# A change to a kernel

A Trainium2 kernel in raw Bass. Each change is traced through the code before it is run; then its result is given, and at the end why.

## The inputs

From the reference program:

~~~python
D_MODEL = 1024
BATCH = 1
SEQ = 512
DEPTH = 2
HEAD_DIM = 64
N_ATTN_HEADS = 8
N_IDX_HEADS = 4
IDX_DIM = 64
TOPK_MAX = 256
POOL_WINDOWS = (2, 4, 8, 16)
N_POOL_GROUPS = 4
POOL_GROUP_DIM = 64
N_MEM_HEADS = 4
N_MEM = 256
D_FF = 2816
Q_BLOCK = 128
EPS = 1e-6
ATTN_W = N_ATTN_HEADS * HEAD_DIM
POOL_W = N_POOL_GROUPS * POOL_GROUP_DIM
MEM_W = N_MEM_HEADS * HEAD_DIM
D_MIX = ATTN_W + POOL_W + MEM_W
IN_SIZES = (ATTN_W, ATTN_W, ATTN_W, N_IDX_HEADS * IDX_DIM, IDX_DIM, N_IDX_HEADS, POOL_W, MEM_W)
IN_OFFSETS = tuple(sum(IN_SIZES[:i + 1]) for i in range(len(IN_SIZES) - 1))
D_IN = sum(IN_SIZES)
kernel_name = "hybrid_dsa_pool_memory_macaron"
_drawn_inputs = setup_inputs
def setup_inputs(seed: int = 0) -> dict:
    key = jax.random.key(seed)
    ks = jax.random.split(key, 24)
    f32 = jnp.float32
    def nrm(k, shape, fan_in):
        return jax.random.normal(k, shape, f32) * (fan_in ** -0.5)
    def gain(k, shape):
        return 1.0 + 0.02 * jax.random.normal(k, shape, f32)
    return {
        "x": jax.random.normal(ks[0], (BATCH, SEQ, D_MODEL), f32),
        "mem": jax.random.normal(ks[1], (BATCH, N_MEM, D_MODEL), f32),
        "ffn1_norm": gain(ks[2], (DEPTH, D_MODEL)),
        "ffn1_gate": nrm(ks[3], (DEPTH, D_MODEL, D_FF), D_MODEL),
        "ffn1_up": nrm(ks[4], (DEPTH, D_MODEL, D_FF), D_MODEL),
        "ffn1_down": nrm(ks[5], (DEPTH, D_FF, D_MODEL), D_FF),
        "mix_norm": gain(ks[6], (DEPTH, D_MODEL)),
        "mem_norm": gain(ks[7], (DEPTH, D_MODEL)),
        "w_in": nrm(ks[8], (DEPTH, D_MODEL, D_IN), D_MODEL),
        "q_norm": gain(ks[9], (DEPTH, HEAD_DIM)),
        "k_norm": gain(ks[10], (DEPTH, HEAD_DIM)),
        "w_pool": nrm(ks[11], (DEPTH, N_POOL_GROUPS, POOL_GROUP_DIM, POOL_GROUP_DIM), POOL_GROUP_DIM),
        "pool_scale": gain(ks[12], (DEPTH, POOL_W)),
        "w_mem_kv": nrm(ks[13], (DEPTH, D_MODEL, 2 * MEM_W), D_MODEL),
        "mq_norm": gain(ks[14], (DEPTH, HEAD_DIM)),
        "mk_norm": gain(ks[15], (DEPTH, HEAD_DIM)),
        "w_out": nrm(ks[16], (DEPTH, D_MIX, D_MODEL), D_MIX),
        "ffn2_norm": gain(ks[17], (DEPTH, D_MODEL)),
        "ffn2_gate": nrm(ks[18], (DEPTH, D_MODEL, D_FF), D_MODEL),
        "ffn2_up": nrm(ks[19], (DEPTH, D_MODEL, D_FF), D_MODEL),
        "ffn2_down": nrm(ks[20], (DEPTH, D_FF, D_MODEL), D_FF),
    }
def setup_inputs(seed=0):
    import zlib
    import numpy as np
    out = dict(_drawn_inputs(seed))
    spreads = {}
    factors = {'ffn1_norm': 3.304,
     'mix_norm': 2.688,
     'mem_norm': 8.0,
     'q_norm': 8.0,
     'k_norm': 8.0,
     'pool_scale': 4.439,
     'mq_norm': 8.0,
     'mk_norm': 8.0,
     'ffn2_norm': 4.679}
    for name, (base, spread) in spreads.items():
        noise = np.random.default_rng([zlib.crc32(name.encode()), seed]).standard_normal(out[name].shape)
        drawn = base * np.exp(spread * noise) if base else spread * noise
        out[name] = __import__('jax').numpy.asarray(drawn.astype(out[name].dtype))
    for name, factor in factors.items():
        out[name] = (out[name] * factor).astype(out[name].dtype)
    return out
~~~

## The kernel

This version passes the check below. Parts that the changes do not touch are left out, as marked.

~~~python
import concourse.bass as bass
from concourse import mybir
P = 128
D = 1024
T = 512
LAYERS = 2
HD = 64
HEADS = 8
IDX_HEADS = 4
MEM_HEADS = 4
MEM = 256
FF = 2816
# ... lines 13 to 15 left out
DC = D // P
TT = T // P
MT = MEM // P
FC = FF // P
SLOT = DC * P
RING = 4
# ... lines 22 to 29 left out
FFN_BASE = (0, _at)
# ... lines 31 to 33 left out
G_Q, G_K, G_MQ, G_MK, G_POOL = (4 * DC + i for i in range(5))
PARAMS = 4 * DC + 4 + 2
ZT = HEADS // 2 * 2 + MEM_HEADS // 2
NORMED = ZT + MEM_HEADS // 2
NROW = 2 * NORMED
C_ID = 0
C_ONES = C_ID + P
# ... lines 41 to 48 stand in the diff
X_PARTS = 4
NEG = -1e30
TAKEN = -3e38
ROUNDS = TOPK // 8
ROUNDS_PER_STEP = 4
# ... lines 54 to 64 stand in the diff
    base = -(-nc.sbuf_base // 64) * 64
    tile_b = T * 4
    def place(name, cols, at, dt=f32, parts=P):
        return nc.alloc_sbuf_tensor_at(name, [parts, cols], dt, offset=at)
    cursor = [base]
    def new(name, cols, dt=f32, parts=P):
        at = cursor[0]
        cursor[0] += -(-cols * 4 // 64) * 64
        return place(name, cols, at, dt, parts)
    x = new("x", DC * T)
    h_at = cursor[0]
    h_hi = new("h_hi", DC * T, f32r)
    h_lo = new("h_lo", DC * T, f32r)
# ... lines 78 to 80 left out
    a_hi_at = cursor[0]
    a_hi = new("a_hi", FC * T, f32r)
    a_lo_at = cursor[0]
    a_lo = new("a_lo", FC * T, f32r)
    r = new("r", T)
    t1 = new("t1", 2 * T)
    t2 = new("t2", 2 * T)
    const = new("const", CONSTS)
    par = new("par", LAYERS * PARAMS)
    wpool = new("wpool", 2 * P)
# ... lines 91 to 96 stand in the diff
    m_lo = a_lo[:, 8 * T:8 * T + DC * MEM]
    z = place("z", ZT * T, a_hi_at + 12 * tile_b)
    mem = place("mem", DC * MEM, a_hi_at)
    u = place("u", 2 * (PAD + T), a_hi_at + 4 * tile_b)
    wa = place("wa", PAD + T, a_hi_at + 4 * tile_b + 2 * (PAD + T) * 4)
    iq = place("iq", 2 * T, a_lo_at)
# ... lines 103 to 109 stand in the diff
    score_at = [0, 0, 2 * P, 5 * P]
    score = place("score", 9 * P, a_lo_at + 18 * tile_b)
    small = a_lo_at + 21 * tile_b
    rmem = place("rmem", MEM, small)
    rowmax, negmax, rowsum, rinv = (
# ... lines 115 to 122 stand in the diff
    def con(at, n=1, parts=P):
        return const[0:parts, at:at + n]
    def sem(name):
        return nc.alloc_semaphore(name)
# ... lines 127 to 131 left out
    params_loaded = sem("params_loaded")
    consts_loaded = sem("consts_loaded")
    x_loaded = [sem(f"x_loaded{q}") for q in range(X_PARTS)]
# ... lines 135 to 151 left out
    proj_ready = sem("proj_ready")
# ... lines 153 to 162 left out
    mcols_ready = sem("mcols_ready")
# ... lines 164 to 167 left out
    acc_score = sem("acc_score")
    bias_ready = sem("bias_ready")
    zsq_ready = sem("zsq_ready")
# ... lines 171 to 176 stand in the diff
    pool_done = sem("pool_done")
    ypool_hi = sem("ypool_hi")
    ypool_lo = sem("ypool_lo")
    logit_done = sem("logit_done")
# ... lines 181 to 191 stand in the diff
    pool_chain = sem("pool_chain")
    ACC = 7
    ACC_BASE = (0, FC * ACC, FC * ACC + 8 * ACC)
    ACC_LAYER = ACC * (2 * FC + 8)
    def unit(n):
        i, h = divmod(n, UNITS_PER_TILE)
        is_mem = h >= HEADS
        return i, (h - HEADS if is_mem else h), is_mem, (MT if is_mem else i + 1)
    def group_end(g):
# ... lines 201 to 206 stand in the diff
        eng.sem_inc(passed, 1)
    with nc.Block() as block:
        @block.sync
        def _(sp):
            def load(n, pos, first=False):
                if not first:
# ... lines 213 to 219 stand in the diff
            load(3, 3, first=True)
            with sp.Fori(1, LAYERS * SLOTS // RING + 1) as i:
                for pos in range(RING):
                    load(i * RING + pos, pos)
            for pos in range(RING):
                sp.wait_ge(w_loaded[pos], 16 * (LAYERS * SLOTS // RING + 1))
            for j in range(DC):
                sp.wait_ge(x_new, 3 * DC * LAYERS + j + 1)
                sp.dma_start(out[:, j * T:(j + 1) * T], chunk(x, j)).then_inc(out_stored, 16)
            sp.wait_ge(out_stored, 16 * DC)
        @block.gpsimd
        def _(pool):
            G = nc.gpsimd
            steps = [0]
            def rest(l, n):
                pos = n[1] % RING
                s = slice(pos * SLOT, (pos + 1) * SLOT)
                pool.wait_ge(w_hi_done, l * SLOTS + n[0] + (n[1] + 1))
                G.tensor_tensor(out=w_lo[:, s], in0=raw[:, s], in1=w_hi[:, s].bitcast(f32),
                                op=ALU.subtract).then_inc(w_ready, 1)
            def step(l, ins):
                steps[0] += 1
                ins.then_inc(pool_chain, 1)
                pool.wait_ge(pool_chain, l * POOL_CHAIN + steps[0])
            def pooling(l):
                wait_apart(pool, proj_ready, (l + 1) * 17)
                for t in (u[:, 0:PAD], u[:, PAD + T:2 * PAD + T], wa[:, 0:PAD]):
                    G.memset(t, 0.0)
                step(l, G.memset(wb[:, 0:PAD], 0.0))
                for i in range(2):
                    ui = u[:, i * (PAD + T):(i + 1) * (PAD + T)]
                    def shifted_sum(p0, dst, src, by):
                        step(l, G.tensor_tensor(out=dst[p0:P, PAD:PAD + T], in0=src[p0:P, PAD:PAD + T],
                                                in1=src[p0:P, PAD - by:PAD + T - by], op=ALU.add))
                    shifted_sum(0, wa, ui, 1)
                    if i == 0:
                        shifted_sum(HD, wb, wa, 2)
                    else:
                        shifted_sum(0, wb, wa, 2)
                        shifted_sum(0, wa, wb, 4)
                        shifted_sum(HD, wb, wa, 8)
                    for half, w in enumerate((wa, wb)):
                        p = slice(half * HD, (half + 1) * HD)
                        G.tensor_tensor(out=w[p, PAD:PAD + 16], in0=w[p, PAD:PAD + 16],
                                        in1=const[p, C_INV + 16 * i:C_INV + 16 * (i + 1)], op=ALU.mult)
                        step(l, G.tensor_scalar(w[p, PAD + 16:PAD + T], w[p, PAD + 16:PAD + T],
                                                const[p, C_INVW + i:C_INVW + i + 1], None, ALU.mult))
                        step(l, G.tensor_tensor(out=ui[p, PAD:PAD + T], in0=w[p, PAD:PAD + T],
                                                in1=ui[p, PAD:PAD + T], op=ALU.subtract))
                    pool.sem_inc(pooled_ready, 1)
            ahead = MIX_BASE["out"] + RING
            with pool.Fori(0, LAYERS) as l:
                with pool.Fori(0, ahead // RING) as i:
                    for pos in range(RING):
# ... lines 274 to 280 stand in the diff
                    rest(l, (0, n))
                with pool.Fori(0, (SLOTS - first) // RING) as i:
                    for pos in range(RING):
# ... lines 284 to 286 left out
        def _(pe):
            def mm(out_, lhsT, rhs, start=True, stop=True):
                return nc.tensor.matmul(out_, lhsT, rhs, start=start, stop=stop, skip_group_check=True)
            def passes(out_, w, act, start, stop):
                (whi, wlo), (ahi, alo) = w, act
                mm(out_, whi, ahi, start, False)
                mm(out_, whi, alo, False, False)
                return mm(out_, wlo, ahi, False, stop)
# ... lines 295 to 299 left out
            def project(l, n, to, hi, lo, width=T, lo_sem=None):
                pe.wait_ge(w_ready, l * SLOTS + (n + 1))
                for k in range(DC):
                    if lo_sem is not None:
                        pe.wait_ge(lo_ready, lo_sem + (k + 1))
                    last = passes(to, weight(n % RING, k * P), pair(hi, lo, k * width, width),
# ... lines 306 to 311 stand in the diff
                for j in range(DC):
                    last = passes(bank[j][:, :], weight(pos, j * P), (hi, lo), start, stop)
                    if j < ACC:
                        last.then_inc(acc_done, 1)
                    else:
                        last.then_inc(slot_done, 1)
            def ffn(l, e):
                ph, ffn_at = 2 * e, FFN_BASE[e]
                def gate_up(f, half, first=False):
                    n = ffn_at + 2 * half
                    pe.wait_ge(gu_free, (l * 2 + e) * FC + (f + (half + 1)))
                    at = l * SLOTS + ffn_at + f * 2 + 2 * half
                    for up in range(2):
                        pos = (n + up) % RING
                        pe.wait_ge(w_ready, at + (up + 1))
                        for k in range(DC):
                            if first and half == 0 and up == 0:
                                pe.wait_ge(lo_ready, (l * 3 + ph) * DC + (k + 1))
                            last = passes(bank[2 * half + up][:, :], weight(pos, k * P),
                                          pair(h_hi, h_lo, k * T), k == 0, k == DC - 1)
                        last.then_inc(slot_done, 1)
# ... lines 333 to 356 left out
            def mix(l):
# ... lines 358 to 428 left out
                pe.wait_ge(v_ready, (l + 1) * TT)
# ... lines 430 to 435 left out
                last.then_inc(mcols_done, 1)
# ... lines 437 to 445 left out
                for i in range(MT):
                    for k in range(DC):
                        s, q = divmod(k, 4)
                        last = passes(bank[5][:, i * MEM:(i + 1) * MEM],
                                      pair(m_hi, m_lo, k * MEM + i * P, P),
# ... lines 451 to 472 stand in the diff
                def logits(n):
                    i, h, is_mem, blocks = unit(n)
# ... lines 475 to 489 stand in the diff
                        last = nc.tensor.transpose(bank[2 + n % 2][:, b * P:(b + 1) * P],
                                                   t1[:, (n % 2) * T + b * P:(n % 2) * T + (b + 1) * P],
                                                   con(C_ID, P))
                    last.then_inc(ptp_done, 1)
# ... lines 494 to 538 stand in the diff
                ffn(l, 1)
        @block.scalar
        def _(act):
            def prepare(l, ph, gain, last_slot):
                for j in range(DC):
                    act.wait_ge(x_new, (l * 3 + ph) * DC + (j + 1))
# ... lines 545 to 555 stand in the diff
            def round_ahead(l, n, off=0):
                pos = (n + RING) % RING
                s = slice(pos * SLOT, (pos + 1) * SLOT)
                act.wait_ge(slot_done, l * SLOTS + off + (n + RING + 1))
                act.wait_ge(w_loaded[pos], 16 * (SLOTS // RING) * l + off * (16 // RING)
                            + 16 * ((n + RING) // RING + 1))
                nc.scalar.activation(w_hi[:, s], raw[:, s], ACT.Copy).then_inc(w_hi_done, 1)
            def ffn(l, e):
# ... lines 564 to 566 left out
                with act.Fori(0, FC // 2) as i:
                    f = i * 2
                    for half in range(2):
# ... lines 570 to 576 left out
                        nc.scalar.activation(a_hi[:, ds(f * T + half * T, T)], chunk(t2, half),
                                             ACT.Copy).then_inc(a_hi_ready, 1)
                down = at + 2 * FC
# ... lines 580 to 593 stand in the diff
                for j in range(DC):
                    s = slice(j * MEM, (j + 1) * MEM)
                    nc.scalar.activation(m_hi[:, s], mem[:, s], ACT.Copy,
                                         scale=par[:, ds(l * PARAMS + (G_MEM + j), 1)])\
                        .then_inc(m_hi_ready, 1)
                round_ahead(l, MIX_BASE["ik"])
                nc.scalar.activation(sq[:, 0:DC * MEM], mem[:, :], ACT.Square).then_inc(msq_ready, 1)
# ... lines 601 to 604 left out
                for i in range(1, TT):
                    for h in range(IDX_HEADS):
                        act.wait_ge(dots_done, l * 12 + (n + 1))
                        if n >= 2:
                            act.wait_ge(acc_score, l * 12 + (n - 1))
                        nc.scalar.activation(chunk(t2, n % 2, T, (i + 1) * P), bank[n % 2][:, 0:(i + 1) * P],
# ... lines 611 to 616 stand in the diff
                nc.scalar.activation(rmem[:, :], bank[2][:, 0:MEM], ACT.Sqrt, bias=con(C_EPS),
                                     scale=1.0 / D).then_inc(mrms_ready, 1)
                act.wait_ge(cols_ready, l + 1)
                for i in range(TT):
                    nc.scalar.activation(chunk(v, i), bank[4 + i][:, :], ACT.Copy,
                                         scale=cols[:, i:i + 1]).then_inc(v_ready, 1)
                def squares(j):
                    act.wait_ge(proj_ready, l * 17 + (5 + j))
                    if j >= 2:
                        act.wait_ge(zsum_done, l * (ZT + 1) + (j - 1))
                    src = mk[:, :] if ORDER[j] == "mk" else chunk(z, ORDER[j])
                    nc.scalar.activation(chunk(t1, j % 2), src, ACT.Square).then_inc(zsq_ready, 1)
# ... lines 629 to 632 left out
                        slot += 1
                    squares(j)
                round_ahead(l, slot)
# ... lines 636 to 653 stand in the diff
                    if n >= 2:
                        act.wait_ge(ptp_done, l * UNITS + (n - 1))
                    nc.scalar.activation(chunk(t1, n % 2, T, blocks * P), chunk(t2, n % 2, T, blocks * P),
                                         ACT.Exp, bias=negmax[:, n:n + 1], scale=HD ** -0.5,
                                         accum_out=rowsum[:, n:n + 1]).then_inc(p_ready, 1)
                def copy_pt(n):
                    blocks = unit(n)[3]
# ... lines 661 to 695 stand in the diff
                ffn(l, 1)
        @block.vector
        def _(dve):
            V = nc.vector
            links = [0]
            def link(l, ins):
                links[0] += 1
                ins.then_inc(dve_chain, 1)
                dve.wait_ge(dve_chain, l * DVE_CHAIN + links[0])
            def prepare(l, ph, gain):
                for j in range(DC):
                    dve.wait_ge(hi_ready, (l * 3 + ph) * DC + (j + 1))
                    V.scalar_tensor_tensor(out=chunk(h_lo, j), in0=chunk(x, j),
                                           scalar=par[:, ds(l * PARAMS + (gain + j), 1)],
                                           in1=chunk(h_hi, j).bitcast(f32), op0=ALU.mult,
                                           op1=ALU.subtract).then_inc(lo_ready, 1)
                dve.wait_ge(sq_ready, (l * 3 + ph) * 2 + 2)
# ... lines 713 to 715 left out
                V.tensor_tensor(out=sq[:, 0:T], in0=sq[:, 0:T], in1=sq[:, T:2 * T],
                                op=ALU.add).then_inc(ssq_ready, 1)
            def invert(l, ph):
                dve.wait_ge(rms_ready, l * 3 + (ph + 1))
# ... lines 720 to 754 left out
            def mix(l):
# ... lines 756 to 793 left out
                def take_largest(i):
                    s = score[:, score_at[i]:score_at[i] + (i + 1) * P]
                    start = links[0]
                    with dve.Fori(0, ROUNDS_PER_STEP) as q:
# ... lines 798 to 800 left out
                        V.match_replace(s, top8[:, :], s, TAKEN).then_inc(dve_chain, 1)
# ... lines 802 to 807 left out
                V.reciprocal(rmem[:, :], rmem[:, :]).then_inc(rmem_ready, 1)
                dve.wait_ge(rmem_ready, l + 1)
                for j in range(ZT + 1):
                    tile = ORDER[j]
                    if tile == "mk":
                        dve.wait_ge(slot_done, l * SLOTS + (RING + MIX_BASE["mk"] + 2))
                        for i in range(2):
                            last = V.tensor_tensor(out=chunk(mk, i, MEM), in0=chunk(bank[4], i, MEM),
                                                   in1=rmem[:, :], op=ALU.mult)
                        last.then_inc(proj_ready, 1)
# ... lines 818 to 820 left out
                                 r[:, :])
                    if steps:
                        take_largest(steps.pop(0))
                assert not steps
                for i in range(2):
                    evacuate(15 + i, MIX_BASE["pu"] + i,
                             u[:, i * (PAD + T) + PAD:(i + 1) * (PAD + T)], bank[2 + i][:, :], r[:, :])
                V.tensor_scalar(score[:, :], score[:, :], TAKEN, NEG, ALU.not_equal,
                                ALU.mult).then_inc(bias_ready, 1)
# ... lines 830 to 851 stand in the diff
                        bias = con(C_CAUSAL, MEM)
                    elif i == 0:
                        bias = con(C_CAUSAL + T - P, P)
                    else:
                        bias = score[:, score_at[i]:score_at[i] + blocks * P]
                    if n >= 2:
                        dve.wait_ge(p_ready, l * UNITS + (n - 1))
                    wait_apart(dve, logit_done, l * UNITS + (n + 1))
                    V.tensor_tensor_reduce(out=chunk(t2, n % 2, T, blocks * P),
                                           in0=bank[n % 2][:, 0:blocks * P], in1=bias, scale=1.0,
                                           scalar=TAKEN, op0=ALU.add, op1=ALU.max,
                                           accum_out=rowmax[:, n:n + 1]).then_inc(lm_ready, 1)
# ... lines 864 to 881 stand in the diff
                    lo, hi = (t[:, (6 if is_mem else 0) * T:(8 if is_mem else 4) * T]
# ... lines 883 to 898 stand in the diff
            dve.wait_ge(params_loaded, 16)
            for q in range(X_PARTS):
# ... lines 901 to 907 stand in the diff
                ffn(l, 1)
            assert links[0] == DVE_CHAIN, links[0]
def _constants():
# ... lines 911 to 915 left out
    c[:, C_BLOCK:C_BLOCK + P] = p[:, None] // HD == p[None, :] // HD
    c[:, C_CAUSAL + T - P:C_CAUSAL + T] = np.where(p[None, :] <= p[:, None], 0, NEG)
    for j in range(NORMED):
# ... lines 919 to 925 stand in the diff
            s = slice(half * HD, (half + 1) * HD)
# ... lines 927 to 932 stand in the diff
def _weight_stream(a, l):
    import numpy as np
    def ffn(gate, up, down):
# ... lines 936 to 944 left out
    parts = ffn(a["ffn1_gate"][l], a["ffn1_up"][l], a["ffn1_down"][l])
# ... lines 946 to 951 left out
def kernel(**inputs):
# ... lines 953 to 958 left out
    params = []
    pool_w = np.zeros((LAYERS, P, 2 * P), np.float32)
# ... lines 961 to 969 left out
    data = {
        "x_t": transposed(a["x"][0]),
        "mem_t": transposed(a["mem"][0]),
        "weights": np.concatenate([p for l in range(LAYERS) for p in _weight_stream(a, l)]
                                  + [np.zeros((RING, P, SLOT), np.float32)], 0),
# ... lines 975 to 980 stand in the diff
    for name, v in data.items():
        arrays[name] = np.ascontiguousarray(v)
        args.append(nc.dram_tensor(name, arrays[name].shape, mybir.dt.from_np(arrays[name].dtype),
# ... lines 984 to 989 left out
~~~

## The check

Each version is built for the chip and then run in the instruction-level simulator with its race detector on. The run must end, and the outputs must be finite and agree with the reference within bounds. A version can fail by a data race, a semaphore race, a deadlock, NaN or inf, wrong values, a read of memory that it has not written, or a refusal by the build. The simulator fills memory that was never written with NaN and refuses most reads of bytes that still belong to an earlier tile.

## Change 1, to the kernel above

~~~diff
--- before.py
+++ after.py
@@ -41,8 +41,7 @@
 C_BLOCK = C_ONES + P
 C_CAUSAL = C_BLOCK + P
 C_SEL = C_CAUSAL + T
-C_SPREAD = C_SEL + NORMED * NROW
-C_INV = C_SPREAD + NORMED * P
+C_INV = C_SEL + NORMED * NROW
 C_INVW = C_INV + 2 * 16
 C_EPS = C_INVW + 2
 CONSTS = C_EPS + 1
@@ -54,11 +53,12 @@
 PAD = 16
 UNITS_PER_TILE = HEADS + MEM_HEADS
 UNITS = TT * UNITS_PER_TILE
-POOL_UNIT = 6
+POOL_UNITS = (24, 30)
 ORDER = [0, 1, 2, 3, 4, 5, 6, 7, "mk", 8, 9]
+NORM_ORDER = [0, 4, 1, 5, 2, 6, 3, 7, 8, 10, 9, 11]
 POOL_CHAIN = 15
-DVE_CHAIN = 112
-def build(nc, x_t, mem_t, weights, pool_w, params, consts, out):
+DVE_CHAIN = 152
+def build(nc, x_t, mem_t, weights, pool_w, params, consts, spreads, out):
     f32, f32r = mybir.dt.float32, mybir.dt.float32r
     ALU, ACT = mybir.AluOpType, mybir.ActivationFunctionType
     ds = bass.ds
@@ -91,6 +91,7 @@
     cols = new("cols", TT + TT * IDX_HEADS)
     rmem_col = new("rmem_col", MT)
     top8 = new("top8", 8)
+    spread = new("spread", NORMED * P, f32r, NROW)
     assert cursor[0] <= nc.sbuf_usable_end, cursor[0]
     y_hi, y_lo = a_hi, a_lo
     m_hi = a_hi[:, 8 * T:8 * T + DC * MEM]
@@ -103,7 +104,9 @@
     ik = place("ik", T, a_lo_at + 2 * tile_b)
     iw = place("iw", T, a_lo_at + 3 * tile_b)
     wb = place("wb", PAD + T, a_lo_at + 4 * tile_b)
-    hrms = place("hrms", T, a_lo_at + 6 * tile_b, parts=NROW)
+    hrms = place("hrms", T, a_lo_at, parts=NROW)
+    hr_hi, hr_lo = (a_lo[0:NROW, i * T:(i + 1) * T] for i in (6, 7))
+    spread_in = place("spread_in", NORMED * P, a_hi_at + 4 * tile_b, parts=NROW)
     v = place("v", TT * T, a_lo_at + 12 * tile_b)
     mk = place("mk", 2 * MEM, a_lo_at + 16 * tile_b)
     mv = place("mv", MT * MEM, a_lo_at + 17 * tile_b)
@@ -115,8 +118,13 @@
         place(name, UNITS, small + (MEM + i * UNITS) * 4)
         for i, name in enumerate(("rowmax", "negmax", "rowsum", "rinv")))
     sq = place("sq", DC * T, a_lo_at + 14 * tile_b)
-    pt = place("pt", 2 * T, h_at)
-    o_sb = place("o_sb", 2 * T, h_at + 2 * tile_b)
+    zn_hi = [h_hi[:, j * T:(j + 1) * T] for j in range(8)] + \
+            [a_hi[:, j * T:(j + 1) * T] for j in (8, 9)] + \
+            [a_hi[:, 10 * T + i * MEM:10 * T + (i + 1) * MEM] for i in range(2)]
+    zn_lo = [h_lo[:, j * T:(j + 1) * T] for j in range(8)] + \
+            [a_lo[:, j * T:(j + 1) * T] for j in (8, 9)] + \
+            [a_lo[:, 10 * T + i * MEM:10 * T + (i + 1) * MEM] for i in range(2)]
+    pt = [place(f"pt{i}", T, a_hi_at + (12 + j) * tile_b) for i, j in enumerate((0, 4))]
     bank = [nc.alloc_psum_tensor(f"bank{i}", [P, 512], f32) for i in range(8)]
     def chunk(t, j, n=T, size=None):
         return t[:, j * n:j * n + (size or n)]
@@ -171,6 +179,12 @@
     zsum_done = sem("zsum_done")
     hrms_ready = sem("hrms_ready")
     hinv_ready = sem("hinv_ready")
+    spread_loaded = sem("spread_loaded")
+    spread_ready = sem("spread_ready")
+    hr_hi_ready = sem("hr_hi_ready")
+    hr_lo_ready = sem("hr_lo_ready")
+    zhi_ready = sem("zhi_ready")
+    zlo_ready = sem("zlo_ready")
     spread_done = sem("spread_done")
     zn_ready = sem("zn_ready")
     pooled_ready = sem("pooled_ready")
@@ -181,11 +195,10 @@
     lm_ready = sem("lm_ready")
     nm_ready = sem("nm_ready")
     p_ready = sem("p_ready")
+    pn_ready = sem("pn_ready")
     ptp_done = sem("ptp_done")
     pt_ready = sem("pt_ready")
     pv_done = sem("pv_done")
-    o_ready = sem("o_ready")
-    ot_done = sem("ot_done")
     yt_hi = sem("yt_hi")
     yt_lo = sem("yt_lo")
     dve_chain = sem("dve_chain")
@@ -201,6 +214,9 @@
         i, is_mem = divmod(g, 2)
         return i * UNITS_PER_TILE + (UNITS_PER_TILE if is_mem else HEADS)
     group_after = {group_end(g): g for g in range(2 * TT)}
+    def y_bank(g):
+        i, is_mem = divmod(g, 2)
+        return bank[6 if is_mem else 4 + i % 2]
     passed = sem("passed")
     def wait_apart(eng, s, value):
         eng.wait_ge(s, value)
@@ -213,7 +229,12 @@
                     sp.wait_ge(w_ready, n + (1 - RING))
                 src = weights[ds(n, 1), :, :].rearrange("a p n -> (a p) n")
                 sp.dma_start(raw[:, pos * SLOT:(pos + 1) * SLOT], src).then_inc(w_loaded[pos], 16)
-            load(0, 0, first=True)
+            sp.dma_start(par[:, :], params[:, :]).then_inc(params_loaded, 16)
+            for q in range(X_PARTS):
+                s = slice(q * DC // X_PARTS * T, (q + 1) * DC // X_PARTS * T)
+                sp.dma_start(x[:, s], x_t[:, s]).then_inc(x_loaded[q], 16)
+                if q == 0:
+                    load(0, 0, first=True)
             load(1, 1, first=True)
             sp.dma_start(const[:, :], consts[:, :]).then_inc(consts_loaded, 16)
             load(2, 2, first=True)
@@ -274,7 +295,11 @@
                         rest(l, (i * RING, pos))
                 for n in range(ahead // RING * RING, ahead):
                     rest(l, (0, n))
-                pool.wait_ge(consts_loaded, 16)
+                for k, j in enumerate(NORM_ORDER):
+                    t = chunk(z, j) if j < ZT else chunk(mk, j - ZT, MEM)
+                    pool.wait_ge(zhi_ready, l * NORMED + (k + 1))
+                    G.tensor_tensor(out=zn_lo[j], in0=t, in1=zn_hi[j].bitcast(f32),
+                                    op=ALU.subtract).then_inc(zlo_ready, 1)
                 pooling(l)
                 first = -(-ahead // RING) * RING
                 for n in range(ahead, first):
@@ -306,6 +331,7 @@
                                   k == 0, k == DC - 1)
                 last.then_inc(slot_done, 1)
             def token_sums(l, ph):
+                pe.wait_ge(consts_loaded, 16)
                 pe.wait_ge(ssq_ready, l * 3 + (ph + 1))
                 mm(bank[4][:, :], con(C_ONES, P), chunk(sq, 0)).then_inc(sum_done, 1)
             def accumulate(pos, hi, lo, start, stop):
@@ -451,22 +477,26 @@
                                       weight(at("mv", s) % RING, q * MEM, MEM), k == 0, k == DC - 1)
                         if i == MT - 1 and q == 3:
                             last.then_inc(slot_done, 1)
-                pe.wait_ge(hinv_ready, l + 1)
-                for j in range(NORMED):
-                    if j < 3:
-                        pe.wait_ge(proj_ready, l * 17 + (14 + j))
+                pe.wait_ge(spread_ready, l + 1)
+                pe.wait_ge(hr_lo_ready, l + 1)
+                for k, j in enumerate(NORM_ORDER):
+                    if k < 3:
+                        pe.wait_ge(proj_ready, l * 17 + (14 + k))
                     else:
-                        pe.wait_ge(zn_ready, l * NORMED + (j - 2))
+                        pe.wait_ge(zn_ready, l * NORMED + (k - 2))
                     n = T if j < ZT else MEM
-                    mm(bank[j % 3][:, 0:n], con(C_SPREAD + j * P, P, NROW), hrms[:, 0:n])\
+                    mm(bank[k % 3][:, 0:n], chunk(spread, j, P), hr_hi[:, 0:n], True, False)
+                    mm(bank[k % 3][:, 0:n], chunk(spread, j, P), hr_lo[:, 0:n], False, True)\
                         .then_inc(spread_done, 1)
-                def pool_maps():
+                def pool_map(i):
                     pe.wait_ge(pool_w_loaded, (l + 1) * 16)
-                    pe.wait_ge(pooled_ready, (l + 1) * 2)
-                    pe.wait_ge(mcols_ready, l + 1)
-                    for i in range(2):
-                        mm(bank[6 + i][:, :], chunk(wpool, i, P),
-                           u[:, i * (PAD + T) + PAD:(i + 1) * (PAD + T)]).then_inc(pool_done, 1)
+                    pe.wait_ge(pooled_ready, l * 2 + (i + 1))
+                    if i == 0:
+                        pe.wait_ge(mcols_ready, l + 1)
+                    else:
+                        pe.wait_ge(ypool_lo, l * 2 + 1)
+                    mm(bank[7][:, :], chunk(wpool, i, P),
+                       u[:, i * (PAD + T) + PAD:(i + 1) * (PAD + T)]).then_inc(pool_done, 1)
                 pe.wait_ge(zn_ready, (l + 1) * NORMED)
                 pe.wait_ge(mv_ready, (l + 1) * MT)
                 pe.wait_ge(proj_ready, (l + 1) * 17)
@@ -475,15 +505,15 @@
                     if n >= 2:
                         pe.wait_ge(lm_ready, l * UNITS + (n - 1))
                     p0, j = HD * (h % 2), h // 2
-                    if is_mem:
-                        qt, kt = HEADS + j, mk[p0:p0 + HD, j * MEM:(j + 1) * MEM]
-                    else:
-                        qt, kt = j, z[p0:p0 + HD, (4 + j) * T:(4 + j) * T + blocks * P]
-                    mm(bank[n % 2][:, 0:blocks * P],
-                       z[p0:p0 + HD, qt * T + i * P:qt * T + (i + 1) * P], kt).then_inc(logit_done, 1)
+                    qt, kt = (8 + j, 10 + j) if is_mem else (j, 4 + j)
+                    if i == 0:
+                        pe.wait_ge(zlo_ready, l * NORMED + (NORM_ORDER.index(kt) + 1))
+                    q = [t[qt][p0:p0 + HD, i * P:(i + 1) * P] for t in (zn_hi, zn_lo)]
+                    k = [t[kt][p0:p0 + HD, 0:blocks * P] for t in (zn_hi, zn_lo)]
+                    passes(bank[n % 2][:, 0:blocks * P], q, k, True, True).then_inc(logit_done, 1)
                 def transpose_p(n):
                     i, h, is_mem, blocks = unit(n)
-                    pe.wait_ge(p_ready, l * UNITS + (n + 1))
+                    pe.wait_ge(pn_ready, l * UNITS + (n + 1))
                     if n >= 2:
                         pe.wait_ge(pt_ready, l * UNITS + (n - 1))
                     for b in range(blocks):
@@ -494,45 +524,32 @@
                 def times_v(n):
                     i, h, is_mem, blocks = unit(n)
                     pe.wait_ge(pt_ready, l * UNITS + (n + 1))
-                    if h == 0 and i > 0:
-                        pe.wait_ge(o_ready, l * 2 * TT + (2 * i - 1 + is_mem))
+                    g = 2 * i + is_mem
+                    before = g - (2 if is_mem else 4)
+                    if h == 0 and before >= 0:
+                        pe.wait_ge(yt_lo, l * 2 * TT + (before + 1))
+                    p0, j = HD * (h % 2), h // 2
                     for b in range(blocks):
                         val = mv[:, b * MEM + h * HD:b * MEM + (h + 1) * HD] if is_mem else \
                             v[:, b * T + h * HD:b * T + (h + 1) * HD]
-                        last = mm(bank[4 + is_mem][:, h * HD:(h + 1) * HD],
-                                  pt[:, (n % 2) * T + b * P:(n % 2) * T + (b + 1) * P], val,
-                                  b == 0, b == blocks - 1)
+                        last = mm(y_bank(g)[p0:p0 + HD, j * P:(j + 1) * P], val,
+                                  pt[n % 2][:, b * P:(b + 1) * P], b == 0, b == blocks - 1)
                     last.then_inc(pv_done, 1)
-                def transpose_o(g):
-                    i, is_mem = divmod(g, 2)
-                    pe.wait_ge(o_ready, l * 2 * TT + (g + 1))
-                    if g >= 2:
-                        pe.wait_ge(yt_lo, l * 2 * TT + (g - 1))
-                    else:
-                        pe.wait_ge(ypool_lo, (l + 1) * 2)
-                    for b in range(2 if is_mem else 4):
-                        last = nc.tensor.transpose(bank[6 + is_mem][:, b * P:(b + 1) * P],
-                                                   o_sb[:, is_mem * T + b * P:is_mem * T + (b + 1) * P],
-                                                   con(C_ID, P))
-                    last.then_inc(ot_done, 1)
                 for n in range(UNITS + 3):
-                    if n == POOL_UNIT:
-                        pool_maps()
+                    if n in POOL_UNITS:
+                        pool_map(POOL_UNITS.index(n))
                     if n < UNITS:
                         logits(n)
-                    if 0 <= n - 1 < UNITS:
-                        transpose_p(n - 1)
                     if 0 <= n - 2 < UNITS:
-                        times_v(n - 2)
-                    if n - 3 + 1 in group_after:
-                        transpose_o(group_after[n - 3 + 1])
+                        transpose_p(n - 2)
+                    if 0 <= n - 3 < UNITS:
+                        times_v(n - 3)
                 pe.wait_ge(yt_lo, (l + 1) * 2 * TT)
                 for k in range(DC):
                     n = at("out", k)
                     pe.wait_ge(w_ready, l * SLOTS + (n + 1))
                     accumulate(n % RING, chunk(y_hi, k), chunk(y_lo, k), k == 0, k == DC - 1)
             pe.sem_inc(slot_done, RING)
-            pe.wait_ge(consts_loaded, 16)
             with pe.Fori(0, LAYERS) as l:
                 ffn(l, 0)
                 mix(l)
@@ -545,11 +562,15 @@
                     nc.scalar.activation(chunk(h_hi, j), chunk(x, j), ACT.Copy,
                                          scale=par[:, ds(l * PARAMS + (gain + j), 1)])\
                         .then_inc(hi_ready, 1)
+                if ph == 0:
+                    for n in range(2 - RING, -1):
+                        round_ahead(l, n)
                 round_ahead(l, last_slot)
                 for half in range(2):
                     s = slice(half * 4 * T, (half + 1) * 4 * T)
                     nc.scalar.activation(sq[:, s], x[:, s], ACT.Square).then_inc(sq_ready, 1)
             def root(l, ph):
+                act.wait_ge(consts_loaded, 16)
                 act.wait_ge(sum_done, l * 3 + (ph + 1))
                 nc.scalar.activation(r[:, :], bank[4][:, :], ACT.Sqrt, bias=con(C_EPS),
                                      scale=1.0 / D).then_inc(rms_ready, 1)
@@ -580,14 +601,16 @@
                 with act.Fori(0, (FC - 1) // RING) as i:
                     for off in range(RING):
                         round_ahead(l, down + off, i * RING)
-                for n in range((FC - 1) // RING * RING, FC - 1):
-                    round_ahead(l, down + n)
+                if e == 0:
+                    for n in range((FC - 1) // RING * RING, FC - 1):
+                        round_ahead(l, down + n)
             def mix(l):
                 prepare(l, 1, G_MIX, MIX_BASE["iq"] - 1)
                 round_ahead(l, MIX_BASE["iq"])
                 act.dma_start(mem[:, :], mem_t[:, :]).then_inc(mem_loaded, 16)
                 act.dma_start(wpool[:, :], pool_w[ds(l, 1), :, :].rearrange("a p n -> (a p) n"))\
                     .then_inc(pool_w_loaded, 16)
+                act.dma_start(spread_in[:, :], spreads[:, :]).then_inc(spread_loaded, 16)
                 round_ahead(l, MIX_BASE["iq"] + 1)
                 root(l, 1)
                 act.wait_ge(mem_loaded, (l + 1) * 16)
@@ -611,6 +634,8 @@
                                              ACT.Relu, scale=HD ** -0.5 * IDX_HEADS ** -0.5)\
                             .then_inc(relu_ready, 1)
                         n += 1
+                act.wait_ge(spread_loaded, (l + 1) * 16)
+                nc.scalar.activation(spread[:, :], spread_in[:, :], ACT.Copy).then_inc(spread_ready, 1)
                 round_ahead(l, MIX_BASE["av"] + 2)
                 round_ahead(l, MIX_BASE["av"] + 3)
                 act.wait_ge(msum_done, l + 1)
@@ -636,18 +661,23 @@
                 act.wait_ge(zsum_done, (l + 1) * (ZT + 1))
                 nc.scalar.activation(hrms[:, :], bank[6][0:NROW, :], ACT.Sqrt, bias=con(C_EPS, 1, NROW),
                                      scale=1.0 / HD).then_inc(hrms_ready, 1)
+                act.wait_ge(hinv_ready, l + 1)
+                nc.scalar.activation(hr_hi[:, :], hrms[:, :], ACT.Copy).then_inc(hr_hi_ready, 1)
                 for n in range(slot + 1, MIX_BASE["out"]):
                     round_ahead(l, n)
                 act.wait_ge(mcols_ready, l + 1)
                 for i in range(MT):
                     nc.scalar.activation(chunk(mv, i, MEM), chunk(bank[5], i, MEM), ACT.Copy,
                                          scale=rmem_col[:, i:i + 1]).then_inc(mv_ready, 1)
-                def pool_hi():
-                    act.wait_ge(pool_done, (l + 1) * 2)
-                    for i in range(2):
-                        nc.scalar.activation(chunk(y_hi, 4 + i), bank[6 + i][:, :], ACT.Copy,
-                                             scale=par[:, ds(l * PARAMS + (G_POOL + i), 1)])\
-                            .then_inc(ypool_hi, 1)
+                for k, j in enumerate(NORM_ORDER):
+                    act.wait_ge(zn_ready, l * NORMED + (k + 1))
+                    t = chunk(z, j) if j < ZT else chunk(mk, j - ZT, MEM)
+                    nc.scalar.activation(zn_hi[j], t, ACT.Copy).then_inc(zhi_ready, 1)
+                def pool_hi(i):
+                    act.wait_ge(pool_done, l * 2 + (i + 1))
+                    nc.scalar.activation(chunk(y_hi, 4 + i), bank[7][:, :], ACT.Copy,
+                                         scale=par[:, ds(l * PARAMS + (G_POOL + i), 1)])\
+                        .then_inc(ypool_hi, 1)
                 def exps(n):
                     i, h, is_mem, blocks = unit(n)
                     act.wait_ge(nm_ready, l * UNITS + (n + 1))
@@ -661,35 +691,30 @@
                     act.wait_ge(ptp_done, l * UNITS + (n + 1))
                     if n >= 2:
                         act.wait_ge(pv_done, l * UNITS + (n - 1))
-                    nc.scalar.activation(chunk(pt, n % 2, T, blocks * P), bank[2 + n % 2][:, 0:blocks * P],
+                    nc.scalar.activation(pt[n % 2][:, 0:blocks * P], bank[2 + n % 2][:, 0:blocks * P],
                                          ACT.Copy).then_inc(pt_ready, 1)
                 def split_y(g):
                     i, is_mem = divmod(g, 2)
                     n = 2 if is_mem else 4
                     y = y_hi[:, (6 if is_mem else 0) * T:(8 if is_mem else 4) * T]
-                    act.wait_ge(ot_done, l * 2 * TT + (g + 1))
+                    act.wait_ge(pv_done, l * UNITS + group_end(g))
                     nc.scalar.activation(y.rearrange("p (c t) -> p c t", t=T)[:, :, i * P:(i + 1) * P],
-                                         bank[6 + is_mem][:, 0:n * P].rearrange("p (c t) -> p c t", t=P),
+                                         y_bank(g)[:, 0:n * P].rearrange("p (c t) -> p c t", t=P),
                                          ACT.Copy).then_inc(yt_hi, 1)
                 for n in range(UNITS + 4):
                     if n < UNITS:
                         exps(n)
-                    if n == POOL_UNIT + 1:
-                        pool_hi()
-                    if 0 <= n - 1 < UNITS:
-                        copy_pt(n - 1)
+                    if n - 1 in POOL_UNITS:
+                        pool_hi(POOL_UNITS.index(n - 1))
+                    if 0 <= n - 2 < UNITS:
+                        copy_pt(n - 2)
                     if n - 4 + 1 in group_after:
                         split_y(group_after[n - 4 + 1])
                 for k in range(DC - 1):
                     round_ahead(l, MIX_BASE["out"] + k)
-            act.dma_start(par[:, :], params[:, :]).then_inc(params_loaded, 16)
-            for q in range(X_PARTS):
-                s = slice(q * DC // X_PARTS * T, (q + 1) * DC // X_PARTS * T)
-                act.dma_start(x[:, s], x_t[:, s]).then_inc(x_loaded[q], 16)
-            for pos in range(RING - 1):
-                round_ahead(0, pos - RING)
             act.wait_ge(params_loaded, 16)
-            act.wait_ge(consts_loaded, 16)
+            round_ahead(0, -RING)
+            round_ahead(0, 1 - RING)
             with act.Fori(0, LAYERS) as l:
                 ffn(l, 0)
                 mix(l)
@@ -830,22 +855,24 @@
                 dve.wait_ge(bias_ready, l + 1)
                 dve.wait_ge(hrms_ready, l + 1)
                 V.reciprocal(hrms[:, :], hrms[:, :]).then_inc(hinv_ready, 1)
+                dve.wait_ge(hr_hi_ready, l + 1)
+                V.tensor_tensor(out=hr_lo[:, :], in0=hrms[:, :], in1=hr_hi[:, :].bitcast(f32),
+                                op=ALU.subtract).then_inc(hr_lo_ready, 1)
                 dve.wait_ge(mcols_done, l + 1)
                 V.tensor_copy(rmem_col[:, :], bank[7][:, 0:MT]).then_inc(mcols_ready, 1)
                 gains = [G_Q] * 4 + [G_K] * 4 + [G_MQ] * 2 + [G_MK] * 2
-                for j in range(NORMED):
-                    dve.wait_ge(spread_done, l * NORMED + (j + 1))
+                for k, j in enumerate(NORM_ORDER):
+                    dve.wait_ge(spread_done, l * NORMED + (k + 1))
                     t = chunk(z, j) if j < ZT else chunk(mk, j - ZT, MEM)
                     V.scalar_tensor_tensor(out=t, in0=t, scalar=par[:, ds(l * PARAMS + gains[j], 1)],
-                                           in1=bank[j % 3][:, 0:T if j < ZT else MEM], op0=ALU.mult,
+                                           in1=bank[k % 3][:, 0:T if j < ZT else MEM], op0=ALU.mult,
                                            op1=ALU.mult).then_inc(zn_ready, 1)
-                def pool_lo():
-                    for i in range(2):
-                        dve.wait_ge(ypool_hi, l * 2 + (i + 1))
-                        V.scalar_tensor_tensor(out=chunk(y_lo, 4 + i), in0=bank[6 + i][:, :],
-                                               scalar=par[:, ds(l * PARAMS + (G_POOL + i), 1)],
-                                               in1=chunk(y_hi, 4 + i).bitcast(f32), op0=ALU.mult,
-                                               op1=ALU.subtract).then_inc(ypool_lo, 1)
+                def pool_lo(i):
+                    dve.wait_ge(ypool_hi, l * 2 + (i + 1))
+                    V.scalar_tensor_tensor(out=chunk(y_lo, 4 + i), in0=bank[7][:, :],
+                                           scalar=par[:, ds(l * PARAMS + (G_POOL + i), 1)],
+                                           in1=chunk(y_hi, 4 + i).bitcast(f32), op0=ALU.mult,
+                                           op1=ALU.subtract).then_inc(ypool_lo, 1)
                 def mask_and_max(n):
                     i, h, is_mem, blocks = unit(n)
                     if is_mem:
@@ -864,18 +891,12 @@
                     dve.wait_ge(lm_ready, l * UNITS + (n + 1))
                     V.tensor_scalar(negmax[:, n:n + 1], rowmax[:, n:n + 1], -HD ** -0.5, None,
                                     ALU.mult).then_inc(nm_ready, 1)
-                def finish(g):
-                    i, is_mem = divmod(g, 2)
-                    end = group_end(g)
-                    n = MEM_HEADS if is_mem else HEADS
-                    dve.wait_ge(pv_done, l * UNITS + end)
-                    if g >= 2:
-                        dve.wait_ge(ot_done, l * 2 * TT + (g - 1))
-                    link(l, V.reciprocal(rinv[:, end - n:end], rowsum[:, end - n:end]))
-                    o = o_sb[:, is_mem * T:is_mem * T + n * HD].rearrange("p (h d) -> p h d", d=HD)
-                    ps = bank[4 + is_mem][:, 0:n * HD].rearrange("p (h d) -> p h d", d=HD)
-                    ri = rinv[:, end - n:end].rearrange("p (h d) -> p h d", d=1).broadcast_to([P, n, HD])
-                    V.tensor_tensor(out=o, in0=ps, in1=ri, op=ALU.mult).then_inc(o_ready, 1)
+                def divide(n):
+                    blocks = unit(n)[3]
+                    dve.wait_ge(p_ready, l * UNITS + (n + 1))
+                    link(l, V.reciprocal(rinv[:, n:n + 1], rowsum[:, n:n + 1]))
+                    t = chunk(t1, n % 2, T, blocks * P)
+                    V.tensor_scalar(t, t, rinv[:, n:n + 1], None, ALU.mult).then_inc(pn_ready, 1)
                 def split_y(g):
                     i, is_mem = divmod(g, 2)
                     n = 2 if is_mem else 4
@@ -883,16 +904,16 @@
                               .rearrange("p (c t) -> p c t", t=T)[:, :, i * P:(i + 1) * P]
                               for t in (y_lo, y_hi))
                     dve.wait_ge(yt_hi, l * 2 * TT + (g + 1))
-                    V.tensor_tensor(out=lo, in0=bank[6 + is_mem][:, 0:n * P]
+                    V.tensor_tensor(out=lo, in0=y_bank(g)[:, 0:n * P]
                                     .rearrange("p (c t) -> p c t", t=P),
                                     in1=hi.bitcast(f32), op=ALU.subtract).then_inc(yt_lo, 1)
                 for n in range(UNITS + 4):
                     if n < UNITS:
                         mask_and_max(n)
-                    if n == POOL_UNIT + 1:
-                        pool_lo()
-                    if n - 2 in group_after:
-                        finish(group_after[n - 2])
+                    if 0 <= n - 1 < UNITS:
+                        divide(n - 1)
+                    if n - 1 in POOL_UNITS:
+                        pool_lo(POOL_UNITS.index(n - 1))
                     if n - 4 + 1 in group_after:
                         split_y(group_after[n - 4 + 1])
                 update(l, 1, ACC_BASE[1] + ACC * (DC - 1), MIX_BASE["out"] + DC, 1.0)
@@ -901,7 +922,6 @@
                 dve.wait_ge(x_loaded[q], 16)
                 dve.sem_inc(x_new, DC // X_PARTS)
             dve.sem_inc(gu_free, 2)
-            dve.wait_ge(consts_loaded, 16)
             with dve.Fori(0, LAYERS) as l:
                 ffn(l, 0)
                 mix(l)
@@ -919,7 +939,6 @@
         for half in range(2):
             row = 2 * j + half
             c[half * HD:(half + 1) * HD, C_SEL + j * NROW + row] = 1
-            c[row, C_SPREAD + j * P + half * HD:C_SPREAD + j * P + (half + 1) * HD] = 1
     for i in range(2):
         for half in range(2):
             w = WINDOWS[2 * i + half]
@@ -927,6 +946,12 @@
             c[s, C_INV + 16 * i:C_INV + 16 * (i + 1)] = 1 / np.minimum(np.arange(16) + 1, w)
             c[s, C_INVW + i] = 1 / w
     c[:, C_EPS] = EPS
+    return c
+def _spread():
+    import numpy as np
+    c = np.zeros((NROW, NORMED * P), np.float32)
+    for row in range(NROW):
+        c[row, row * HD:(row + 1) * HD] = 1
     return c
 def _by_output(w, n):
     return w.reshape(DC, P, n, P).transpose(2, 1, 0, 3).reshape(n, P, SLOT)
@@ -975,6 +1000,7 @@
         "pool_w": pool_w,
         "params": np.concatenate(params, 1),
         "consts": _constants(),
+        "spreads": _spread(),
     }
     nc = bacc.Bacc("TRN2", target_bir_lowering=False, num_devices=1)
     arrays, args = {}, []
~~~

### Trace

1. Hunks in diff order.
   - Constants: `C_SPREAD` leaves `const`; `POOL_UNIT = 6` becomes `POOL_UNITS = (24, 30)`; `DVE_CHAIN` goes from 112 to 152.
   - SBUF: a new f32r `spread`; `hrms` moves to a_lo tile 0; `hr_hi`/`hr_lo` take a_lo tiles 6 and 7; `spread_in` takes a_hi from tile 4; `zn_hi`/`zn_lo` take h_hi/h_lo, tiles 8 and 9, and tile 10; `pt` takes a_hi tiles 12 and 16; `o_sb` is removed.
   - Semaphores: spread, hr, zhi/zlo and pn are added; `o_ready` and `ot_done` are removed.
   - SP and ACT startup: DMAs move queue; waits on `consts_loaded` move.
   - Pool: `zn_lo` subtractions precede `pooling`.
   - PE: spread in two f32r passes; `pool_map(i)` in bank 7; logits in three passes; `times_v` writes transposed y into banks 4, 5 and 6; `transpose_o` is removed.
   - ACT: a weight rounding moves between FFN end and `prepare`; spread, hr and zn copies are added; `pool_hi(i)`; `split_y` reads `y_bank`.
   - DVE: `hr_lo`, `divide` and `pool_lo(i)`; `finish` is removed.
   - Host: `_spread()` and a new argument.

2. Space and counts. `const` loses 12*128 = 1536 columns and `spread` adds 1536 columns, so growth is zero. `finish` made one link per group, 8 in all; `divide` makes one per unit, 48 in all. 112 - 8 + 48 = 152 matches the constant.

3. Startup rounding. Are slots still rounded once each? Before the loop come n = -4 and -3; in `prepare` with ph 0, `range(2 - RING, -1)` gives -2, then `last_slot` -1. At the end of FFN 2 the `Fori` covers down+0..19, which are the next layer's -4 and -3, and down+20 is skipped because the next `prepare` does it. No cycle arises.

4. `consts_loaded`. PE waits in `token_sums` before `con(C_ONES, P)`; ACT waits in `root` before `C_EPS`. DVE first reads constants after results of those (`rms_ready`), and Pool reads `C_INV` after `proj_ready` from DVE. The transitive waits cover them.

5. Spread path. `spread_in` occupies a_hi tiles 4 to 6, overlapping `u`. ACT copies it before its `mrms_ready` instruction. The DVE line consuming `mrms_ready` is among those left out, but the printed `rmem` reciprocal precedes the evacuations into `u`. `hrms` over iq is written after ACT has waited for all `dots_done`. The chain `hinv_ready`, `hr_hi_ready`, `hr_lo_ready`, then `pe.wait_ge(hr_lo_ready, l + 1)` orders the split.

6. `zn` and `pt`. Does `pt[0]` (a_hi 12 = z tile 0) destroy a source of `zn_lo[0]`? `NORM_ORDER` starts 0, 4, and `logits(0)` waits for `zlo_ready` of index 1 plus 1, which is 2. `copy_pt(0)` follows that logit through exp, divide and transpose, so z tiles 0 and 4 are consumed first. Later kt values 5, 6, 7, 10, 11 wait for 4, 6, 8, 10, 12. The 64-partition outputs in `times_v` start at 0 or 64, legal column tiles; their accumulation groups run one after another, so a `first_mm` clear breaks no open sum, by the Trainium skill's PSUM page.

7. Pipeline depth. Unit n: PE iteration n+2 transposes after `pn_ready` n+1 from DVE iteration n+1; `exps(n)` waits for `ptp_done` n-1, supplied by PE iteration n. For n = 2 that is the transpose of unit 0 at PE iteration 2. At the last units `n in range(UNITS + 3)` reaches `times_v(47)` at iteration 50. No cycle is visible.

8. Pooling buffers against y. `u` starts at a_hi tile 4 with 2*528 columns. u0 covers relative columns 0..527 and u1 528..1055; u1's data lie at 544..1055. Tile 6 begins at relative 1024, so u1's last 32 tokens occupy tile 6 columns 0..31. `wa` begins at 1056, tile 6 column 32, and ends at 1583, tile 7 column 47.
   `y_hi` is `a_hi`, and memory groups write `y_hi[:, 6T:8T]`. Group ends are 8, 12, 20, 24, ...; ACT's `split_y(1)` runs at its iteration 15, with i = 0, writing columns 0..127 of tiles 6 and 7. Those bytes are u1's tail and much of `wa`.

9. What orders that write after pooling? `split_y(1)` waits only for `pv_done` of 12. Through PE this reaches `zlo_ready` 12, which Pool signals before `pooling(l)` starts. `pooled_ready` is first awaited in `pool_map(0)` at PE iteration 24. The removed `transpose_o` held `pe.wait_ge(ypool_lo, (l + 1) * 2)` for early groups, which kept y writes behind both pool maps; no replacement exists. Thus Pool's reads and writes of `wa` and u1, and ACT's write of tiles 6 and 7, have no ordering.

10. The values too. PE's `pool_map(1)` at iteration 30 comes after `logits(29)`, which waits for `lm_ready` 28, hence DVE iteration 27, past its own `split_y(1)` and `yt_hi` 2. So ACT's write is always before that read, and u1's tail is either overwritten by y or overwritten back by late Pool work. Groups 3 and following write columns 128 onward, and group 3 at iteration 27 again touches `wa`.

11. A second overlap. `pool_map(0)` now waits for `pooled_ready` `l*2 + 1`, one half only. `pool_lo(0)` then writes `chunk(y_lo, 4)`, a_lo tile 4, which is `wb`. Pool uses `wb` for i = 1 (`shifted_sum(0, wb, wa, 2)`), and nothing makes `pool_lo(0)` wait for the second `pooled_ready`. This pair is unordered as well.

12. Weighing. The build-time counts agree and no wait cycle was found. The unordered pair of step 9 exists on every schedule and occurs in layer 0, well before any output is compared. The corrupted u1 would give wrong values later, but the race detector should object first, to ACT's `split_y` of the first memory group against Pool's `wa`/`u` accesses. The forecast is a data race.

Verdict before the run: it fails with a data race (chance of passing: 4 in 100).

### Result

The version failed with a data race.

~~~text
RaceCondition: Single-core race (core 0)
WRITE(a_hi_55) without proper synchronization with prior op READ(u_69) which is Pool instruction #147, but this WRITE is only synchronized with Pool instructions through #133.
Prior Instruction I-306 :  PL TensorTensor out=[dt.float32@wa_70_set+16:[[528, 128], [1, 512]]] in=[dt.float32@u_69_set+544:[[1056, 128], [1, 512]], dt.float32@u_69_set+543:[[1056, 128], [1, 512]]] op=AluOpType.add  update:S[pool_chain]++1
Current Instruction I-4280 : ACT Activation wait:S[pv_done]>=R[Activation_tmp_4237] out=[dt.float32r@a_hi_55_set+3072:[[11264, 128], [512, 2], [1, 128]]] in=[dt.float32@bank6_set:[[512, 128], [1, 256]], 0, 1, 0] func=ActivationFunctionType.Copy  update:S[yt_hi]++1
~~~

## Trying a fix

Step 9 found this: Pool #147 reads `u_69` while ACT I-4280 writes `a_hi_55` at 3072, ordered only through #133. Moving the maps to (24, 30) removed the guard. The maps must precede the first memory group's last `times_v`; step 11 needs both `pooled_ready` counts.

~~~diff
--- before.py
+++ after.py
@@ -54,5 +54,5 @@
 UNITS_PER_TILE = HEADS + MEM_HEADS
 UNITS = TT * UNITS_PER_TILE
-POOL_UNITS = (24, 30)
+POOL_UNITS = (8, 14)
 ORDER = [0, 1, 2, 3, 4, 5, 6, 7, "mk", 8, 9]
 NORM_ORDER = [0, 4, 1, 5, 2, 6, 3, 7, 8, 10, 9, 11]
@@ -491,5 +491,5 @@
                 def pool_map(i):
                     pe.wait_ge(pool_w_loaded, (l + 1) * 16)
-                    pe.wait_ge(pooled_ready, l * 2 + (i + 1))
+                    pe.wait_ge(pooled_ready, (l + 1) * 2)
                     if i == 0:
                         pe.wait_ge(mcols_ready, l + 1)
~~~

PE iteration 14 runs `pool_map(1)` before `times_v(11)`, whose `pv_done` releases `split_y(1)`, so the write of tiles 6 and 7 follows all of `pooling` and the read of u1. The double count also frees `wb` before `pool_lo(0)`. ACT and DVE serve map 0 at iteration 9, so no wait cycle appears. No count or space changes. The remaining risk is a fault hidden behind this early race, in `divide`, the split logits or the next feed-forward. Chance of passing: 77 in 100.

The patched version passed the check.

The pass confirms that both maps placed before `times_v(11)` order the write; no chip ran it. Neither edit was tested alone. It is a cure that gives up the late maps and the per-half wait, so PE waits for all pooling before `logits(8)`. "Moving the maps to (24, 30) removed the guard" is incomplete: deleting `transpose_o` removed its `ypool_lo` wait too. "Must precede" is too strong: separate buffers could serve. A restored wait alone could not. With the maps at 24 and 30, `split_y(1)` would wait for a map that itself comes only after `yt_hi` 2, by step 10, and the kernel would deadlock.

## Why change 1 failed

The rule is the Trainium skill's architecture page: engines are ordered only by semaphores. Before the change two waits protected the shared bytes: the map at PE iteration 6 awaited both halves of `pooled_ready`, and `transpose_o` awaited `ypool_lo`. A chip would likely be harmed (not run): the write precedes `pool_map(1)`'s read on every schedule, so y replaces u1's tail or enters Pool's sums, or a late write by Pool replaces y.

The trace in hindsight. The forecast before the first run was right. Step 9 decided it, with the layout of step 8.

Step 3 is false in "down+0..19, which are the next layer's -4 and -3": only down+18 and down+19 are those two, and the other eighteen belong to the current layer; its conclusion stands. Step 5 rests partly on a left-out DVE line, as it says.

Step 11's second fault is real by the code, though the message does not name it and no run showed it alone. The patched version lacks it, since `pool_map(0)` now awaits both halves.

To carry over. When a change deletes a stage that held a semaphore wait, or delays one, list each buffer overlaid on the later stage's output and find, in bytes and semaphore values, what now keeps that write behind the other engine's last access.
